# A change to a kernel

A Trainium2 kernel in raw Bass. Each change is traced through the code before it is run; then its result is given, and at the end why.

## The inputs

From the reference program:

~~~python
D_MODEL = 1024
BATCH = 1
SEQ = 512
DEPTH = 1
N_META = 16
BLOCK = 128
LEAD = BLOCK
FOX_HD = 64
FOX_HEADS = D_MODEL // FOX_HD
FOX_W = FOX_HEADS * FOX_HD
RET_HEADS = 4
RET_DK = D_MODEL // (2 * RET_HEADS)
RET_DV = 2 * RET_DK
RET_QK = RET_HEADS * RET_DK
RET_V = RET_HEADS * RET_DV
D_FF = ((8 * D_MODEL // 3 + 127) // 128) * 128
IN_SIZES = (FOX_W, FOX_W, FOX_W, FOX_HEADS, RET_QK, RET_QK, RET_V, RET_V, D_MODEL, D_MODEL)
N_IN = sum(IN_SIZES)
IN_SPLITS = [int(s) for s in np.cumsum(IN_SIZES)[:-1]]
EPS = 1e-6
GN_EPS = 1e-5
ROPE_BASE = 10000.0
FORGET_BIAS_INIT = 3.0
NEG = -1e30
_first_inputs = first_inputs
_narrow_inputs = first_inputs
DEPTH_2 = 2
GRID_W = 64
CTX_LEN = 256
HEAD_DIM = 64
NA_HEADS = 6
NA_WIN_R = 8
NA_WIN_C = 16
SG_GROUPS = 4
SG_CHUNK = 128
GQA_Q_HEADS = 6
GQA_KV_HEADS = 2
Q_BLOCK = 128
ROPE_THETA = 10000.0
D_A = NA_HEADS * HEAD_DIM
D_B = SG_GROUPS * HEAD_DIM
D_C = GQA_Q_HEADS * HEAD_DIM
D_MIX = D_A + D_B + D_C
N_MOD = 6
def setup_inputs(seed=0):
    out = dict(first_inputs(seed))
    for name, value in second_inputs(seed + 1).items():
        if name != "x":
            out[name + "_2"] = value
    return out
def setup_inputs(seed=0):
    import zlib
    import numpy as np
    out = dict(_drawn_inputs(seed))
    spreads = {}
    factors = {'b_mod_2': 4.01,
     'rpb_2': 34.637,
     'b_s_2': 35.327,
     'g_sgu_2': 39.426,
     'g_q_2': 8.0,
     'g_k_2': 8.0,
     'g_out_2': 8.0}
    for name, (base, spread) in spreads.items():
        noise = np.random.default_rng([zlib.crc32(name.encode()), seed]).standard_normal(out[name].shape)
        drawn = base * np.exp(spread * noise) if base else spread * noise
        out[name] = jnp.asarray(drawn.astype(out[name].dtype))
    for name, factor in factors.items():
        out[name] = (out[name] * factor).astype(out[name].dtype)
    return out
~~~

## The kernel

This version passes the check below. Parts that the changes do not touch are left out, as marked.

~~~python
import concourse.bass as bass
from concourse import mybir
import numpy as np
F32 = mybir.dt.float32
F32R = mybir.dt.float32r
BF16 = mybir.dt.bfloat16
U16 = mybir.dt.uint16
ACT = mybir.ActivationFunctionType
ALU = mybir.AluOpType
AX = mybir.AxisListType.X
D = 1024
KT = 8
# ... lines 13 to 22 left out
NW, AHEAD = 4, 1
# ... lines 24 to 33 left out
HEADS = [6, 7, 8, 9, 10, 11, 0, 1, 2, 3, 4, 5]
class Signal:
    def __init__(self, sem, step=1):
        self.sem, self.step, self.n, self.at, self.known = sem, step, 0, {}, False
    def did(self, *keys):
        self.n += self.step
        for k in keys:
            self.at[k] = self.n
        return self.sem, self.step
    def here(self, key):
        self.at[key] = self.n
    def of(self, key):
        return self.sem, self.at[key] if self.known else 0
    def so_far(self):
        return self.sem, self.n
class Counted:
    def then_inc(self, sem, step):
        return self
class Count:
    def matmul(self, *a, **k):
        return Counted()
    def transpose(self, *a, **k):
        return Counted()
    def activation(self, *a, **k):
        return Counted()
    def tensor_tensor(self, *a, **k):
        return Counted()
    def tensor_scalar(self, *a, **k):
        return Counted()
    def scalar_tensor_tensor(self, *a, **k):
        return Counted()
    def tensor_tensor_scan(self, *a, **k):
        return Counted()
    def tensor_reduce(self, *a, **k):
        return Counted()
    def tensor_copy(self, *a, **k):
        return Counted()
    def reciprocal(self, *a, **k):
        return Counted()
    def bn_stats(self, *a, **k):
        return Counted()
    def bn_aggr(self, *a, **k):
        return Counted()
    def memset(self, *a, **k):
        return Counted()
    def dma_start(self, *a, **k):
        return Counted()
    def wait_ge(self, *a, **k):
        return None
    def preload_act_table_set(self, *a):
        return None
class Shared:
    def __init__(self, nc, A, out):
        self.nc, self.A, self.out = nc, A, out
        self.order, self.bank_of, self.slot, self.before, self.opened, self.attends = [], {}, {}, {}, {}, {}
        self.mm = Signal(nc.alloc_semaphore("matmuls"))
        self.hi = Signal(nc.alloc_semaphore("weight_high"))
        self.lo = Signal(nc.alloc_semaphore("weight_low"))
        self.act = Signal(nc.alloc_semaphore("scalar_results"))
        self.dve = Signal(nc.alloc_semaphore("vector_results"))
        self.pool = Signal(nc.alloc_semaphore("pool_results"))
        self.w_in = [Signal(nc.alloc_semaphore(f"weight_in{i}"), 16) for i in range(NW)]
        self.x_in = [Signal(nc.alloc_semaphore(f"x_in{i}"), 16) for i in range(4)]
        self.const_in = Signal(nc.alloc_semaphore("const_in"), 16)
        self.ctx_in = Signal(nc.alloc_semaphore("ctx_in"), 16)
        self.copied = [Signal(nc.alloc_semaphore(f"copied_{x}"), 16) for x in ("high", "low")]
        self.stored = Signal(nc.alloc_semaphore("stored"), 16)
        self.loads = {}
        self.PS = nc.alloc_psum_tensor("PS", [128, 8, 512], F32)
        self.buffers()
        self.plans()
    def signals(self):
        return [self.mm, self.hi, self.lo, self.act, self.dve, self.pool, self.const_in, self.ctx_in,
                *self.copied, self.stored, *self.w_in, *self.x_in, *self.loads.values()]
    def load(self, key):
        if key not in self.loads:
            self.loads[key] = Signal(self.nc.alloc_semaphore("load_" + "_".join(map(str, key))), 16)
        return self.loads[key]
    def at(self, name, shape, dt, offset):
        assert offset % 32 == 0, (name, offset)
        size = 2 if dt in (BF16, U16) else 4
        for s in shape[1:]:
            size *= s
        assert BASE + offset + size <= 229368, (name, offset + size)
        t = self.nc.alloc_sbuf_tensor_at("r_" + name, shape, dt, offset=BASE + offset)
        return t, (offset + size + 31) // 32 * 32
    def buffers(self):
        at = self.at
        self.H, p = at("H", [128, KT, NMETA + TX + TC], F32, 0)
        self.Wf, p = at("Wf", [128, NW, 1024], F32, p)
        self.slots = []
        p = self.weight_slots("base", 3, p)
        self.V, p = at("V", [128, NVEC], F32, p)
        self.CF, p = at("CF", [128, 5, 128], F32, p)
        self.CB, p = at("CB", [128, 2, 128], U16, p)
        self.MOD, p = at("MOD", [128, 2, 48, 2], F32, p)
        self.RS, p = at("RS", [128, 3, 528], F32, p)
        self.SM, p = at("SM", [128, 112], F32, p)
        P0 = p
        self.ONES, self.BLK, self.IDF, self.PRM, self.PAX = (self.CF[:, i, :] for i in range(5))
        self.IDB, self.MSKB = self.CB[:, 0, :].bitcast(BF16), self.CB[:, 1, :].bitcast(BF16)
        self.X1, self.H1, self.H2 = [None, None], [None, None], [None, None]
        self.X1[0], p = at("X1h", [128, 8, T1], F32R, P0)
        self.SQ1, _ = at("SQ1", [128, 8, T1], F32, P0)
        self.XC1, _ = at("XC1", [128, 8, T1], F32, p)
        self.X1[1], P1 = at("X1l", [128, 8, T1], F32R, p)
        self.H1[0], p = at("H1h", [128, 8, T1], F32R, P1)
        self.H1[1], p = at("H1l", [128, 8, T1], F32R, p)
        self.TM1, p = at("TM1", [128, 2, 264], F32, p)
        CR1, _ = at("CR1", [128, 2, 1024], F32, p)
        self.H2[0], p = at("H2h", [128, 8, T1], F32R, P1)
        self.H2[1], p = at("H2l", [128, 8, T1], F32R, p)
        self.TM2, p = at("TM2", [128, 2, 256], F32, p)
        CR2, CR2e = at("CR2", [128, 1024], F32, p)
        self.YT, p = at("YT", [128, 4, 1024], F32, P1)
        self.YB, P2 = at("YB", [128, 8, TX], F32, p)
        self.RQ, p = at("RQ", [128, 4, TX], F32, P2)
        self.RK, p = at("RK", [128, 4, T1], F32, p)
        self.VR, P3 = at("VR", [128, 5, 1024], F32, p)
        self.weight_slots("values", 2, p)
        self.CS, p = at("CS", [128, 2, T1], F32, TOP)
        self.RT, p = at("RT", [128, 2, T1], F32, p)
        self.DT, p = at("DT", [128, 4, T1], F32, P3)
        self.SS, p = at("SS", [128, 2, 5, 128], F32, p)
        self.ST, p = at("ST", [128, 4, 8], F32, p)
        self.AG, p = at("AG", [128, 4, 4, 2], F32, p)
        self.AY, p = at("AY", [128, 2, 4, 4], F32, p)
        self.SG, p = at("SG", [128, 8, 512], F32, p)
        self.Q, p = at("Q", [128, 2, TX], F32, P2)
        self.K, p = at("K", [128, 2, T1], F32, p)
        self.VF, p = at("VF", [128, 5, 1024], F32, p)
        self.SEL, p = at("SEL", [128, 16, 128], U16, p)
        self.CP, p = at("CP", [128, T1], BF16, p)
        self.SQT, p = at("SQT", [128, 2, T1], F32, p)
        self.Pb, p = at("Pb", [128, 1344], F32, p)
# ... lines 169 to 231 left out
    def weight_slots(self, name, n, p):
        h, p = self.at(f"W{name}h", [128, n, 1024], F32R, p)
        l, p = self.at(f"W{name}l", [128, n, 1024], F32R, p)
        for i in range(n):
            self.slots.append((name, h[:, i, :], l[:, i, :]))
# ... lines 237 to 247 left out
    def w_arrived(self, i):
        return self.w_in[i % NW].sem, 16 * (i // NW + 1)
# ... lines 250 to 257 left out
    def plans(self):
# ... lines 259 to 268 left out
        def loaded(i, k):
            return [(self.x_in[2 * i + k // 4], "x"), (self.const_in, "all")]
# ... lines 271 to 297 left out
        self.latent_units = [LatentUnits(self, l) for l in range(2)]
# ... lines 299 to 330 left out
class Norm:
    def __init__(self, p, id, chunks, scale, bias, dst, off, XC, SQ, PA, ready, needs):
        self.id, self.chunks, self.scale, self.bias, self.dst, self.off = id, chunks, scale, bias, dst, off
# ... lines 334 to 363 left out
    def out(self, i, k):
        return [(self.p.pool if k >= 4 else self.p.dve, ("low", self.id, i, k // 4))]
# ... lines 366 to 404 left out
def ret_before(s, c):
    all_ = [(s, c) for s in range(8) for c in range(len(ret_item(s)[2]))]
    n = all_.index((s, c)) - 2
# ... lines 408 to 414 left out
def fox_slot(which, m, i):
    return FOX_ORDER.index((which, m, i)) % 2
def fox_before(which, m, i):
    n = FOX_ORDER.index((which, m, i)) - 2
    return FOX_ORDER[n] if n >= 0 else None
def stacked_fox(p, h):
    return [(p.act, ("sk_twice", h)), (p.pool, ("sq_low", h)), (p.pool, ("sk_low", h)), (p.dve, ("sk_low", h))]
# ... lines 422 to 440 left out
def qk_slot(l, s, c):
    return qk_means(l).index((s, c)) % 2
def qk_before(l, s, c):
    n = qk_means(l).index((s, c)) - 2
# ... lines 445 to 450 left out
def ffn_items(f, lag, gate, others=()):
# ... lines 452 to 458 left out
    for i, x in enumerate(items):
        out.append(x)
        while n < len(others) and n * (len(items) - 24) < (i - 12) * len(others):
            out.append((others[n], 0, None))
# ... lines 463 to 473 left out
def woven(items, chains):
# ... lines 475 to 477 left out
    while pos < len(items) or any(todo):
        due = [j for j in range(len(chains)) if todo[j] and at[j] is not None and at[j] <= t]
        if due:
            j = min(due, key=lambda j: at[j])
            s, took, later = todo[j].pop(0)
            out.append(s)
            if s[0] == "root":
                out.append(("apply", *s[1:]))
# ... lines 486 to 489 left out
        if pos < len(items) and (gate is None or (not todo[gate] and at[gate] is not None and at[gate] <= t)):
            out.append(items[pos][0])
# ... lines 492 to 501 left out
def first_sequence(p):
# ... lines 503 to 505 left out
    items += [(("close", "top"), 0, None), (("open", "values", [(p.mm, ("fo", "f1", 2, 7, 1))]), 0, None)]
    items += [(("rk", s, 0), 2.8, 2) for s in range(4)]
    items.append((("bar", "mix"), 0, 3))
    for s in range(4):
        items.append((("rk", s, 1), 2.8, 3))
        if s >= 2:
            items.append((("radd", s - 2), 0, None))
        if s >= 1:
            items.append((("rturn", s - 1), 0.9, None))
    items.append((("close", "values"), 0, None))
    chains = [(chain([n1], 0), None, 8.0), (chain([n1], 1), None, 11.0)]
    chains += [(chain([n2], c), ends[c], 1.9) for c in (0, 1)]
    return woven(items, chains)
def head_items(l):
    if l == 0:
        return [(s, c) for c in range(3) for s in range(3)]
    return [(2, 0)] + [(s, c) for c in (1, 2) for s in (2, 0, 1)]
def projection_items(l, gate):
    items = []
    heads = head_items(l)
    for n, (s, c) in enumerate(heads):
        if c == 2 and heads[n - 1][1] == 1:
            items.append((("bar", f"x{l}"), 0, gate(2)))
        first = all(x[0] != s for x in heads[:n])
        last = all(x[0] != s for x in heads[n + 1:])
        items.append((("qk", l, s, first, last, c), 2.8, gate(c)))
    return items + [(("tick", l, 1), 0.5, None), (("tick", l, 2), 0.5, None), (("close", "latent"), 0, None)]
def second_sequence(p):
    f, n3, a = p.ffns["f2"], p.norms["n3"], p.norms["a0"]
    items = [(("open", "mixed", [(p.mm, ("branch", 1, 7, 0))]), 0, None)]
    items += [(("wo", m, c), 2.8, None) for m, c in lagged(range(8), 2, 4)]
    ends = [last_of(items, "wo", c, None) for c in (0, 1)]
    items += [(("close", "mixed"), 0, None), (("open", "top", [(p.mm, ("mixout", 7, 1))]), 0, None)]
    items.append((("vectors", 1), 0, None))
    items += ffn_items(f, 4, lambda c: c, mod_steps(1))
    done = last_of(items, "fb", 1, f)
    ends += [last_of(items, "fo", c, f) for c in (0, 1)]
    items += [(("close", "top"), 0, None), (("open", "latent", [(p.mm, ("fo", "f2", 2, 7, 1))]), 0, None)]
    items += projection_items(0, lambda c: 2 + c)
    chains = [(chain([n3], c), ends[c], 1.9) for c in (0, 1)] + [(chain([a], 0), done, 0.0)]
    chains += [(chain([a], c + 1), ends[2 + c], 0.8) for c in (0, 1)]
    return woven(items, chains)
def latent_sequence(p, l):
    f, b, c_, d = p.ffns[f"g{l}"], p.norms[f"b{l}"], p.norms[f"c{l}"], p.norms[f"d{l}"]
    nc = len(f.chunks)
    lag = 2 if nc == 3 else 4
    items = [(("open", "top", p.fence(f"att{l}")), 0, None)]
    items += [(("oo", l, m, c), 2.8, None) for m, c in lagged(range(8), nc, lag)]
    ends = [last_of(items, "oo", c, l) for c in range(nc)]
    items += ffn_items(f, lag, lambda c: c)
    ends += [last_of(items, "fo", c, f) for c in range(nc)]
    chains = [(chain([b, c_], c), ends[c], 0.8) for c in range(nc)]
    items.append((("close", "top"), 0, None))
    if l == 0:
        a = p.norms["a1"]
        items.append((("open", "latent", [(p.mm, ("fo", "g0", 2, 7, 2))]), 0, None))
        items += projection_items(1, lambda c: 3 + c)
        chains += [(chain([d, a], c), ends[nc + c], 0.8) for c in range(nc)]
        return woven(items, chains)
    chains += [(chain([d], c), ends[nc + c], 0.8) for c in range(nc)]
    return woven(items, chains)
def by_columns(x):
    return x.rearrange("p (c r) -> p r c", r=8)
def by_rows(x):
    return x.rearrange("p (r c) -> p r c", c=64)
def key_rows(h):
    return 64 * (h % 2) if h < 6 else 64 * (h % 6 // 3) if h % 3 == 0 else None
def second_keys(p, l, h):
    by = [p.act, p.dve] if h == 6 else p.copied
    return [(by[0], ("sk_twice", l, h)), (by[1], ("sk_low", l, h))]
def key_slot(h):
    return h % 2 if h < 6 else h // 3 % 2
class Unit:
    def __init__(self, n, h, i, half, blocks, ready, out, add=(), bias=None, keys=()):
        self.n, self.h, self.i, self.half, self.blocks, self.ready, self.keys = n, h, i, half, blocks, ready, keys
        self.out, self.add, self.bias, self.hooks, self.head_done = out, add, bias, [], False
class FoxUnits:
    def __init__(self, p):
        self.p, self.id, self.l, self.units, self.joined, self.lag, self.slots = p, "fox", None, [], True, 2, 4
        late = fox_steps(False)
        for h in range(16):
            sel, v = p.SEL[:, h, :].bitcast(BF16), h // 2 * 128
            for i in range(4):
                n = 144 + 128 * i
                a = 16 + 128 * i
                if n > 512:
                    add = [(p.IDB, p.MSKB[:, 0:512 - a], a, 512), (sel, p.CP[:, 0:512], 0, 512),
                           (p.IDB, p.MSKB[:, 512 - a:n - a], 512, n), (sel, p.CP[:, 512:n], 512, n)]
                else:
                    z = max(n, 256)
                    add = [(p.IDB, p.MSKB[:, 0:n - a], a, n), (sel, p.CP[:, 0:z], 0, z)]
                keys = [(0, max(256, min(n, 512)), 0)] + ([(512, n, 512)] if n > 512 else [])
                d = Unit(n, h, i, h % 2,
                         [16 + 128 * j for j in range(i + 1)],
                         stacked_fox(p, h) + [(p.dve, "cumulated")], None, add, None, keys)
                d.head_done = i == 3
                d.hooks = [("fox", *x[1:]) for x in late if x[0] == 4 * h + i]
                self.units.append(d)
    def qk(self, d, a, z):
        p, s, c = self.p, d.h % 2, d.i * 128
        return p.QS[:, s, c:c + 128], p.KS[:, s, a:z], p.KL[:, s, a:z]
    def exps(self, u, a, z):
        o = [0, 144, 416, 816][u % 4]
        return self.p.Pb[:, o + a:o + z]
    def turned(self, d):
        a = 128 * FOX_TURNED[d.i]
        m = 128 * FOX_PLACE.index(d.i)
        return self.p.PT[:, a:a + 128 * (d.i + 1)], self.p.MT[:, m:m + 128]
    def products(self, h):
        p, v = self.p, h * 64
        PT = p.PT
        for j in range(5):
            w = p.VF[:, j + 1, v:v + 64] if j < 4 else p.VF[0:NMETA, 0, v:v + 64]
            if j == 4:
                yield 0, w, p.MT[:, 0:256], 0, 256
                yield 64, w, p.MT[:, 256:512], 0, 256
                continue
            if j == 0:
                yield 0, w, PT[:, 0:256], 0, 256
            else:
                a = 128 * (FOX_TURNED[3] + j)
                yield 0, w, PT[:, a:a + 128], 128, 256
            a = 128 * (FOX_TURNED[1] + j)
            if j < 2:
                yield 64, w, PT[:, a:a + 512].rearrange("p (s x) -> p s x", x=256)[:, :, 0:128], 0, 256
            elif j == 2:
                a = 128 * (FOX_TURNED[2] + j)
                yield 64, w, PT[:, a:a + 128], 128, 256
class LatentUnits:
    def __init__(self, p, l):
        self.p, self.id, self.l, self.PT, self.units, self.joined, self.lag = p, f"l{l}", l, p.PTA, [], False, 2
        self.slots = 3
        self.last, self.out_by = {}, {}
        nz = 6 - 2 * l
        for n, h in enumerate(HEADS):
            kh = h if h < 6 else 3 * (h // 3)
            ready = [(p.dve if h == 6 else p.pool, ("sq_low", l, h)), (p.act, ("sk_high", l, kh)),
                     (p.pool, ("sk_low", l, kh)), *second_keys(p, l, kh)]
            head = []
            for i in range(nz):
                if h < 6:
                    V, half, col = p.VA[:, :, h // 2 * 128:h // 2 * 128 + 128], h % 2, h * 64
                    context = [V[:, 3, :], V[:, 4, :]]
                else:
                    V, half, col = p.VC, (h - 6) // 3, 640 + (h - 6) * 64
                    context = [V[:, 4, :], V[:, 5, :]]
                out, bias = p.OT[:, i, col:col + 64], None
                if i >= 4:
                    m, keys, blocks = 256, [(0, 256, 512)], [(0, 128, context[0]), (128, 128, context[1])]
                elif h >= 6:
                    m, keys = 768, [(0, 512, 0), (512, 768, 512)]
                    blocks = [(128 * j, 128, V[:, j, :]) for j in range(6)]
                else:
                    m, keys = 512, [(0, 256, [0, 64, 192, 256][i]), (256, 512, 512)]
                    blocks = [[(64, 128, V[:, 0, :]), (0, 64, V[0:64, 5, :])],
                              [(0, 128, V[:, 0, :]), (128, 128, V[:, 1, :])],
                              [(0, 128, V[:, 1, :]), (128, 128, V[:, 2, :])],
                              [(64, 128, V[:, 2, :]), (192, 64, V[0:64, 6, :])]][i]
                    blocks = blocks + [(256, 128, context[0]), (384, 128, context[1])]
                    b = 256 * [0, 1, 1, 2][i]
                    bias = p.BR[:, h % 2, b:b + 256]
                head.append(Unit(m, h, i, half, blocks, ready, out, (), bias, keys))
                if h in (5, 11):
                    self.out_by[i, 0 if h == 5 else 2] = len(self.units) + i
            self.units += head
            self.last[h] = len(self.units) - 1
            if h < 5:
# ... lines 673 to 680 stand in the diff
                    if j < 2 * nz:
                        head[i].hooks.append(("squares", j // 2, 1 + j % 2))
            if h == 11:
                head[3].hooks.append(("bias_add", 0))
            if h == 5:
                head[0].hooks.append(("root", 6, 18))
                for i in (1, 2, 3):
                    for j in range(nz)[2 * i - 2:2 * i]:
                        head[i].hooks += [("scale", j, 1), ("scale", j, 2)]
        self.units[nz].hooks.append(("gate_guess",))
        self.units[nz + 1].hooks.append(("gate_root",))
        for i in range(nz):
            self.units[i].hooks.append(("gate_stats", i))
            self.units[nz + 1 + i].hooks.append(("gate_scale", i))
            self.units[nz + 3 + i].hooks.append(("gating", i))
            self.units[nz + 3 + i].hooks.append(("gated", i))
    def qk(self, d, a, z):
        p, s, ks, c = self.p, d.h % 2, key_slot(d.h), d.i * 128
        return p.QSA[:, s, c:c + 128], p.KSA[:, ks, a:z], p.KLA[:, ks, a:z]
    def exps(self, u, a, z):
        return self.p.PbA[:, u % 3, a:z]
class Engine:
    def __init__(self, p):
        self.p = p
    def begin(self, e):
        self.e, self.used, self.next, self.fin, self.tile, self.partial = e, 0, 0, set(), {}, []
    def get(self, name, idx, cols, raw=False):
        i = self.used
        self.used += 1
        if len(self.p.order) == i:
            self.p.order.append((name, idx, cols, raw))
        assert self.p.order[i] == (name, idx, cols, raw)
        self.ahead()
        return i
    def finished(self, i):
        self.fin.add(i)
        self.ahead()
    def ahead(self):
        order, before = self.p.order, self.p.before
        while self.next < len(order) and self.next <= self.used + AHEAD:
            i = self.next
            if not order[i][3]:
                if before[i] is not None and before[i] not in self.fin:
                    return
                self.split(i)
            self.next += 1
    def split(self, i):
        pass
    def bar(self, name):
        self.mark.here(("bar", name))
    def partial_sum(self, N, kind, i):
        n = len(self.partial)
        self.partial.append((kind, N.id, i))
        return n % 3, self.partial[n - 3] if n >= 3 else None
    def run(self, steps):
        for s in steps:
            self.step(*s)
class TensorE(Engine):
# ... lines 739 to 768 left out
    def mm3(self, o, wh, wl, xh, xl, first, last):
        self.e.matmul(o, wh, xh, start=first, stop=False)
        self.e.matmul(o, wh, xl, start=False, stop=False)
        return self.e.matmul(o, wl, xh, start=False, stop=last)
# ... lines 773 to 831 left out
    def tile_item(self, name, idx, kt, X, off, at, key, freed, first, last, ready=None, start=0):
# ... lines 833 to 847 left out
        if last:
# ... lines 849 to 852 left out
    def step(self, what, *a):
# ... lines 854 to 900 left out
        elif what == "qk":
            l, s, first, last, c = a
            N = p.norms[f"a{l}"]
            dst, nm, m, chs, g, mul = qk_item(l, s)
            self.tile_item(f"w2_{nm}", (l, m), 8, p.X2, 16, N.chunks[c], ("qk3", l, s, c),
                           (p.act, ("qk3", l, s, c)), first, last,
# ... lines 907 to 925 left out
        x, before = self.partial_sum(N, kind, i)
# ... lines 927 to 1060 left out
    def attention(self, A):
        n = len(A.units)
        for u in range(n + A.lag + 1):
# ... lines 1064 to 1069 left out
            if not A.joined and u > A.lag:
                self.values(A, u - A.lag - 1)
    def scores(self, A, u):
        p, e = self.p, self.e
        d = A.units[u]
        for hook in d.hooks:
# ... lines 1076 to 1080 left out
        for a, z, k in d.keys:
            extra = [x for x in d.add if a <= x[2] < z]
            q, high, low = A.qk(d, k, k + z - a)
            e.matmul(p.psb2(b, a, z), q, high, start=True, stop=False)
            t = e.matmul(p.psb2(b, a, z), q, low, start=False, stop=not extra)
# ... lines 1086 to 1104 left out
    def values(self, A, u):
        p, e = self.p, self.e
        d = A.units[u]
        b = self.take(("c", A.id, u), (p.dve, ("o", A.id, u)), part="c")
        e.wait_ge(*p.act.of(("pt", A.id, u)))
        n = len(d.blocks)
        for j, (c, r, v) in enumerate(d.blocks):
            t = e.matmul(p.psb(b, 128), A.PT[0:r, u % 2, j * 128:j * 128 + 128], v, start=j == 0, stop=j == n - 1)
        t.then_inc(*p.mm.did(("c", A.id, u)))
# ... lines 1114 to 1186 left out
    def latent_attention(self, l):
        p, e = self.p, self.e
        A = p.latent_units[l]
# ... lines 1190 to 1200 left out
            self.features(p.OT, tiles, (3, 4, 5, 6, 7, 0, 1, 2), ("of", l, ci), lambda f: (p.dve, ("of", l, ci, f)),
                          lambda f: [(p.scaled_by(f)[0], ("scaled", l, tiles[-1], p.scaled_by(f)[1]))])
# ... lines 1203 to 1215 left out
class ScalarE(Engine):
# ... lines 1217 to 1240 left out
    def end_tile(self, name, idx, last):
        if last:
            self.finished(self.tile[name, idx])
    def step(self, what, *a):
        p, e = self.p, self.e
        if what in ("fa", "fb"):
            f, j, c = a
            first, last = f.ends(c)
# ... lines 1249 to 1254 left out
            self.end_tile(f.tag + "_in", idx, last)
        elif what == "fo":
            f, (ci, m), c = a
            first, last = f.ends(c)
            self.begin_tile(f"{f.tag}_out{ci}", (m,), CH[ci][1] * 128, first)
            self.end_tile(f"{f.tag}_out{ci}", (m,), last)
# ... lines 1261 to 1297 left out
        elif what == "qk":
            l, s, first, last, c = a
# ... lines 1300 to 1308 left out
            self.end_tile(f"w2_{nm}", (l, m), last)
# ... lines 1310 to 1313 left out
        x, before = self.partial_sum(N, kind, i)
# ... lines 1315 to 1334 left out
    def guess(self, y, x, eps, key):
        e, act = self.e, self.p.act
        self.log_tables()
        e.activation(y, x, ACT.Ln, bias=self.p.vec("eps", EPS.index(eps))).then_inc(*act.did((*key, "ln")))
# ... lines 1339 to 1347 left out
    def apply(self, N, i):
# ... lines 1349 to 1352 left out
        for g in (0, 1):
# ... lines 1354 to 1363 left out
            e.activation(N.to4(i, g, 0), N.xc4(i, g), ACT.Copy).then_inc(*p.act.did(("high", N.id, i, g)))
# ... lines 1365 to 1478 left out
        before = fox_before(which, m, i)
# ... lines 1480 to 1488 left out
        before = fox_before(which, m, i)
# ... lines 1490 to 1492 left out
    def stack(self, h):
# ... lines 1494 to 1503 left out
        e.activation(p.KS[o:o + 64, s, :], k, ACT.Copy).then_inc(*p.act.did(("sk_twice", h)))
    def attention(self, A):
        self.log_tables()
        n = len(A.units)
        for u in range(n + A.lag):
            if u < n:
                for hook in A.units[u].hooks:
# ... lines 1511 to 1542 left out
    def hook(self, A, f, *a):
        if f == "fox":
            self.fox_step(*a)
        elif f == "queries":
            self.latent_queries(A.l, *a)
        elif f == "keys":
# ... lines 1549 to 1591 left out
            else:
                self.lin_tok("w2_z", l * 2 + s - 14)
            self.tick(l, s)
            if s < 10:
                for c, (c0, n) in enumerate(chs):
                    e.wait_ge(*p.mm.of(("qk", l, s, c)))
                    o, src = p.qk_out(l, s, c), p.psb(p.bank(("qk", l, s, c)), n)
                    if n == 512:
                        o, src = by_columns(o), by_rows(src)
                    e.activation(o, src, ACT.Copy,
                                 scale=mul if g is None else 1.0).then_inc(*p.act.did(("qk", l, s, c)))
            elif s < 14:
                m = s - 10
                e.wait_ge(*p.mm.of(("v", l, m, 0)))
                if m == 3:
                    e.wait_ge(*p.mm.of(("vt", l, 0)))
                e.activation(by_columns(p.VT[:, m % 3, 0:512]), by_rows(p.psb(p.bank(("v", l, m, 0)))),
                             ACT.Copy).then_inc(*p.act.did(("v", l, m, 0)))
            else:
                dst = (p.ZU, p.ZV)[s - 14]
                for i in range(6 - 2 * l):
                    e.wait_ge(*p.mm.of(("z", l, s - 14, i)))
                    self.logs = False
                    e.activation(dst[:, i, :], p.psb(p.bank(("z", l, s - 14, i)), 256), ACT.Gelu_apprx_tanh).then_inc(
                        *p.act.did(("z", l, s - 14, i)))
            if 11 <= s < 15:
                self.value_tiles(l, s - 11)
        self.bar(f"qkv{l}")
    def value_tiles(self, l, m):
        p, e = self.p, self.e
        b = p.bank(("vt", l, m))
        e.wait_ge(*p.mm.of(("vt", l, m)))
        if m == 3:
            e.activation(p.VC[:, 4:6, :], p.psb2(b, 512, 768).rearrange("p (t n) -> p t n", n=128),
                         ACT.Copy).then_inc(*p.act.did(("vt", l, m)))
            return
        e.activation(p.VA[:, 4, m * 128:m * 128 + 128], p.psb2(b, 512, 640), ACT.Copy).then_inc(*p.act.did())
        e.activation(p.VA[0:64, 5:7, m * 128:m * 128 + 128],
                     p.psb2(b, 640, 896, 64).rearrange("p (t n) -> p t n", n=128), ACT.Copy).then_inc(
            *p.act.did(("vt", l, m)))
    def tick(self, l, s):
        for t, f, c in qk_steps(l, s):
            if f == "mean":
                self.head_square(l, t, c)
    def head_square(self, l, s, c):
        p, e = self.p, self.e
        n = qk_item(l, s)[3][c][1]
        e.wait_ge(*p.act.of(("qk", l, s, c)))
        before = qk_before(l, s, c)
        if before:
            e.wait_ge(*p.mm.of(("hm", *before)))
        e.activation(p.SQA[:, qk_slot(l, s, c), 0:n], p.qk_out(l, s, c), ACT.Square).then_inc(
            *p.act.did(("hsq", l, s, c)))
        e.wait_ge(*p.mm.of(("hm", l, s, c)))
        if qk_means(l).index((s, c)) > 0:
            e.wait_ge(*p.dve.of(("hs", l, *qk_means(l)[qk_means(l).index((s, c)) - 1])))
        self.guess(p.RS[:, 1, 0:n], p.psb(p.bank(("hm", l, s, c)), n), 1e-6, ("hguess", l, s, c))
# ... lines 1649 to 1667 stand in the diff
        p, e = self.p, self.e
        nz = 6 - 2 * l
        e.wait_ge(*p.dve.of(("zag", l, nz - 1)))
        self.guess(p.SM[:, 60:60 + nz], p.zvar(l), 1e-6, ("zguess", l))
    def group_squares(self, l, i, g):
        p, e = self.p, self.e
        a, z = GR[g]
        A = p.latent_units[l]
        e.wait_ge(*p.dve.of(("zg", l, i, 3) if g == 1 else ("o", A.id, A.out_by[i, g])))
        if self.sq_last:
            e.wait_ge(*p.act.of(self.sq_last))
        self.sq_last = ("gsq", l, i, g)
        e.activation(p.SQ3[:, 0:z - a], p.OT[:, i, a:z], ACT.Square,
                     accum_out=p.SM[:, 32 + 6 * g + i:33 + 6 * g + i]).then_inc(*p.act.did(("gsq", l, i, g)))
    def group_root(self, l, a, z):
        p, e = self.p, self.e
        e.wait_ge(*p.dve.of(("groot", l, a)))
        self.guess(p.SM[:, 72 + a:72 + z], p.SM[:, 32 + a:32 + z], 0.0, ("ggroup", l, a))
    def group_scale(self, l, i, g):
        p, e = self.p, self.e
        o = p.OT[:, i, GR[g][0]:GR[g][1]]
        e.wait_ge(*p.dve.of(("grecip", l, 6)))
        e.activation(o, o, ACT.Copy, scale=p.SM[:, 72 + 6 * g + i:73 + 6 * g + i]).then_inc(
            *p.act.did(("scaled", l, i, g)))
    def latent_attention(self, l):
        p = self.p
        self.fence(f"qkv{l}")
        self.sq_last = None
        self.latent_queries(l, 6)
        self.latent_keys(l, 6)
        self.latent_second_keys(l, 6)
        self.attention(p.latent_units[l])
        self.bar(f"att{l}")
    def output(self, l):
        p, e = self.p, self.e
        nz = 6 - 2 * l
        self.fence(f"att{l}")
        for i in range(nz):
            self.group_squares(l, i, 0)
        self.group_root(l, 0, 6)
        for ci in (1, 0) if l == 0 else (0,):
            c0, n = QS[l][ci]
            for f in (3, 4, 5, 6, 7, 0, 1, 2):
                e.wait_ge(*p.mm.of(("of", l, ci, f)))
                o, src = p.O[0][:, f, c0 - 16:c0 - 16 + n], p.psb(p.bank(("of", l, ci, f)), n)
                if n == 512 and f not in (3, 4):
                    o, src = by_rows(o), by_columns(src)
                e.activation(o, src, ACT.Copy,
                             scale=p.vec(f"gout{l}", f)).then_inc(*p.act.did(("of_high", l, ci, f)))
    def program(self, e):
        self.begin(e)
        p = self.p
        e.dma_start(p.V[:, :], p.A["vec"]).then_inc(*p.const_in.did())
        e.dma_start(p.CF[:, :, :], p.A["cf"]).then_inc(*p.const_in.did())
        e.dma_start(p.CB[:, :, :], p.A["cb"]).then_inc(*p.const_in.did("all"))
        self.run(p.sequences[0])
        self.retention()
        self.fox()
# ... lines 1726 to 1732 left out
class VectorE(Engine):
# ... lines 1734 to 1754 left out
    def end_tile(self, name, idx, last):
        if last:
            self.finished(self.tile[name, idx])
    def step(self, what, *a):
        p, e = self.p, self.e
        if what in ("fa", "fb"):
            f, j, c = a
            first, last = f.ends(c)
# ... lines 1763 to 1766 left out
            self.end_tile(f.tag + "_in", idx, last)
        elif what == "fo":
            f, (ci, m), c = a
            first, last = f.ends(c)
            self.begin_tile(f"{f.tag}_out{ci}", (m,), CH[ci][1] * 128, first)
            self.residual(f, ci, m, c)
            self.end_tile(f"{f.tag}_out{ci}", (m,), last)
# ... lines 1774 to 1801 left out
        elif what == "qk":
            l, s, first, last, c = a
            nm, m = qk_item(l, s)[1:3]
            self.begin_tile(f"w2_{nm}", (l, m), 1024, first)
            self.end_tile(f"w2_{nm}", (l, m), last)
# ... lines 1807 to 1859 left out
    def apply(self, N, i):
# ... lines 1861 to 1870 left out
        if N.dst is not None:
            e.wait_ge(*p.act.of(("high", N.id, i, 0)))
            e.tensor_tensor(N.to4(i, 0, 1), N.xc4(i, 0), N.to4(i, 0, 0).bitcast(F32), ALU.subtract).then_inc(
                *p.dve.did(("low", N.id, i, 0)))
# ... lines 1875 to 2055 left out
    def stack(self, h):
# ... lines 2057 to 2060 left out
        e.tensor_tensor(p.KL[o:o + 64, s, :], p.K[r0:r0 + 64, m % 2, :], p.KS[r0:r0 + 64, s, :].bitcast(F32),
                        ALU.subtract).then_inc(*p.dve.did(("sk_low", h)))
# ... lines 2063 to 2071 left out
        before = fox_before(which, m, i)
# ... lines 2073 to 2099 left out
    def maximum(self, A, u):
        p, e = self.p, self.e
        d = A.units[u]
        for hook in d.hooks:
# ... lines 2104 to 2158 left out
    def lows(self, src, Y, key, high):
        p, e = self.p, self.e
        for k in range(8):
            e.wait_ge(*p.act.of((*high, k)))
# ... lines 2163 to 2247 left out
    def latent_low_keys(self, l, h):
        p, e = self.p, self.e
        r, s = key_rows(h), key_slot(h)
        o = 64 - r
        e.wait_ge(*p.act.of(("sk_high", l, h)))
        e.tensor_tensor(p.KLA[o:o + 64, s, :], p.head_keys(h), p.KSA[r:r + 64, s, :].bitcast(F32),
                        ALU.subtract).then_inc(*p.dve.did(("sk_low", l, h)))
# ... lines 2255 to 2292 left out
    def latent_attention(self, l):
# ... lines 2294 to 2297 left out
        self.attention(p.latent_units[l])
        self.bar(f"att{l}")
    def output(self, l):
# ... lines 2301 to 2306 left out
        for ci in (1, 0) if l == 0 else (0,):
            c0, n = QS[l][ci]
            for f in (3, 4, 5, 6, 7, 0, 1, 2):
                e.wait_ge(*p.act.of(("of_high", l, ci, f)))
                o = p.O[1][:, f, c0 - 16:c0 - 16 + n]
                high = p.O[0][:, f, c0 - 16:c0 - 16 + n].bitcast(F32)
                src = p.psb(p.bank(("of", l, ci, f)), n)
                if n == 512 and f not in (3, 4):
                    o, high, src = by_rows(o), by_rows(high), by_columns(src)
                e.scalar_tensor_tensor(o, src, p.vec(f"gout{l}", f), high, ALU.mult, ALU.subtract).then_inc(
# ... lines 2317 to 2330 left out
class PoolE(Engine):
# ... lines 2332 to 2366 left out
    def lows(self, N, i):
# ... lines 2368 to 2370 left out
        e.wait_ge(*p.act.of(("high", N.id, i, 1)))
        e.tensor_tensor(N.to4(i, 1, 1), N.xc4(i, 1), N.to4(i, 1, 0).bitcast(F32), ALU.subtract).then_inc(
            *p.pool.did(("low", N.id, i, 1)))
# ... lines 2374 to 2424 left out
    def stack(self, h):
# ... lines 2426 to 2434 left out
        e.tensor_tensor(p.KL[r0:r0 + 64, s, :], p.K[r0:r0 + 64, m % 2, :], p.KS[r0:r0 + 64, s, :].bitcast(F32),
                        ALU.subtract).then_inc(*p.pool.did(("sk_low", h)))
    def attention(self, A):
        for d in A.units:
            for hook in d.hooks:
                self.hook(A, *hook)
    def hook(self, A, f, *a):
        if f == "fox":
            self.fox_step(*a)
        elif f == "queries":
            self.latent_low_queries(A.l, *a)
        elif f == "keys":
# ... lines 2447 to 2481 left out
    def latent_low_keys(self, l, h):
        p, e = self.p, self.e
        if key_rows(h) is not None:
            r, s = key_rows(h), key_slot(h)
            e.wait_ge(*p.act.of(("sk_high", l, h)))
            e.wait_ge(*p.pool.so_far())
            e.tensor_tensor(p.KLA[r:r + 64, s, :], p.head_keys(h), p.KSA[r:r + 64, s, :].bitcast(F32),
                            ALU.subtract).then_inc(*p.pool.did(("sk_low", l, h)))
    def bias_load(self, A, h):
        p, e = self.p, self.e
        if h >= 2:
            e.wait_ge(*p.dve.of(("biased", A.id, A.last[h - 2] - (2 - 2 * A.l))))
# ... lines 2494 to 2496 left out
        b = p.BR[:, h % 2, :]
        e.wait_ge(*p.pool.so_far())
        e.wait_ge(*p.load(("rpb", A.l, h)).of("in"))
        e.wait_ge(*p.load(("bm", A.l)).of("in"))
        e.tensor_tensor(b, b, p.BM[:, :], ALU.add).then_inc(*p.pool.did(("bias", A.id, h)))
    def gate_scale(self, l, i):
        p, e = self.p, self.e
        e.wait_ge(*p.dve.of(("zs", l, i)))
        e.wait_ge(*p.pool.so_far())
        e.wait_ge(*p.load(("gs", l)).of("in"))
        e.tensor_tensor(p.ZV[:, i, :], p.ZV[:, i, :], p.GS[:, :], ALU.mult).then_inc(*p.pool.did(("zn", l, i)))
    def group_scale(self, l, i):
        p, e = self.p, self.e
        o = p.OT[:, i, GR[1][0]:GR[1][1]]
        e.wait_ge(*p.dve.of(("grecip", l, 6)))
        e.wait_ge(*p.pool.so_far())
        e.tensor_scalar(o, o, p.SM[:, 78 + i:79 + i], None, ALU.mult).then_inc(*p.pool.did(("scaled", l, i, 1)))
    def latent_attention(self, l):
        p = self.p
        self.fence(f"qkv{l}")
        self.latent_low_keys(l, 6)
        self.bias_load(p.latent_units[l], 0)
        self.attention(p.latent_units[l])
        self.bar(f"att{l}")
    def program(self, e):
        self.begin(e)
        p = self.p
        for i in range(4):
            e.wait_ge(*p.x_in[i].of("x"))
        self.vectors(0)
        e.dma_start(p.H[:, :, T1:T1 + TC], p.A["ctx"]).then_inc(*p.ctx_in.did("x"))
        self.run(p.sequences[0])
        self.retention()
        self.fox()
        self.bar("m1")
        for l in range(2):
            self.run(p.sequences[1 + l])
            self.projections(l)
            self.latent_attention(l)
        self.run(p.sequences[3])
class SyncE(Engine):
    def weight(self, i):
        p, e = self.p, self.e
        name, idx, cols, raw = p.order[i]
        src = p.A[name]
        for j in idx:
            src = src[j]
        if i >= NW:
            if p.order[i - NW][3]:
                e.wait_ge(*p.dve.of(("w", i - NW)))
            else:
                e.wait_ge(*p.lo.of(i - NW))
        e.dma_start(p.Wf[:, i % NW, 0:cols], src).then_inc(*p.w_in[i % NW].did(i))
    def second_keys(self, l):
        p, e = self.p, self.e
        for n, h in enumerate(HEADS):
            if key_rows(h) is not None and h != 6:
                r, s = key_rows(h), key_slot(h)
                o = 64 - r
                e.wait_ge(*p.act.of(("sk_high", l, h)))
                e.dma_start(p.KSA[o:o + 64, s, :].bitcast(F32), p.KSA[r:r + 64, s, :].bitcast(F32)).then_inc(
                    *p.copied[0].did(("sk_twice", l, h)))
                e.wait_ge(*p.pool.of(("sk_low", l, h)))
                e.dma_start(p.KLA[o:o + 64, s, :].bitcast(F32), p.KLA[r:r + 64, s, :].bitcast(F32)).then_inc(
                    *p.copied[1].did(("sk_low", l, h)))
    def program(self, e):
        self.begin(e)
        p = self.p
        for i in range(4):
            k, (c0, n) = 4 * (i % 2), TWO[i // 2]
            e.dma_start(p.H[:, k:k + 4, c0:c0 + n], p.A["x0"][:, k:k + 4, c0:c0 + n]).then_inc(*p.x_in[i].did("x"))
        for i in range(len(p.order)):
            if i in p.attends:
                self.second_keys(p.attends[i])
            self.weight(i)
        d1 = p.norms["d1"]
        for i, (c0, n) in enumerate(d1.chunks):
            for k in range(0, 8, 2):
                e.wait_ge(*p.act.of(("end", "d1", i, k + 1)))
                e.dma_start(p.out[:, k:k + 2, c0 - 16:c0 - 16 + n], p.H[:, k:k + 2, c0:c0 + n]).then_inc(
                    *p.stored.did("all"))
        e.wait_ge(*p.stored.of("all"))
def build(nc, A, out):
    p = Shared(nc, A, out)
    pe, act, dve, pool, sp = TensorE(p), ScalarE(p), VectorE(p), PoolE(p), SyncE(p)
    pe.program(Count())
    act.program(Count())
    dve.program(Count())
    pool.program(Count())
    sp.program(Count())
    for s in p.signals():
        s.known, s.n = True, 0
    with nc.Block() as block:
        block.sync(sp.program)
        block.gpsimd(pool.program)
        block.scalar(act.program)
        block.tensor(pe.program)
        block.vector(dve.program)
def _window():
    q, j, t = np.arange(128)[:, None, None], np.arange(256)[None, None, :], np.arange(3)[None, :, None]
    cq = np.array([0, 16, 48])[t] + q // 8
    ck = np.array([0, 8, 32])[t] + j // 8
    first = np.clip(cq - 8, 0, 48)
    dr = j % 8 - q % 8 + 7
    dr, dc = np.broadcast_arrays(dr, np.clip(ck - cq + 15, 0, 30))
    return dr, dc, (ck >= first) & (ck < first + 16)
def _consts():
    f = np.float32
    cf = np.zeros((128, 5, 128), f)
    cf[:, 0, :] = 1.0 / 1024
    for a in (0, 64):
        cf[a:a + 64, 1, a:a + 64] = 1.0 / 64
    cf[:, 2, :] = np.eye(128)
    q = np.arange(128)
    cf[(q + 64) % 128, 3, q] = 1.0
    cf[q ^ 16, 4, q] = 1.0
    cb = np.zeros((128, 2, 128), np.uint16)
    cb[q, 0, q] = 0x3F80
    cb[:, 1, :] = np.where(q[None, :] > q[:, None], 0xF14A, 0)
    sel = np.zeros((128, 16, 128), np.uint16)
    for h in range(16):
        for a in (0, 32, 64):
            sel[a + h, h, :] = 0x3F80
    half = 64
    inv = (f(10000.0) ** (-(np.arange(half, dtype=f) / f(half)))).astype(f)
    ang = (np.arange(T1, dtype=f)[None, :] * inv[:, None]).astype(f)
# ... lines 2623 to 2638 left out
def _layout(i):
# ... lines 2640 to 2653 left out
    w = i["w_in"][0]
# ... lines 2655 to 2717 left out
    A = {k[3:]: nc.dram_tensor(k, v.shape, mybir.dt.from_np(v.dtype), kind="ExternalInput").ap()
         for k, v in arrays.items()}
# ... lines 2720 to 2724 left out
~~~

## The check

Each version is built for the chip and then run in the instruction-level simulator with its race detector on. The run must end, and the outputs must be finite and agree with the reference within bounds. A version can fail by a data race, a semaphore race, a deadlock, NaN or inf, wrong values, a read of memory that it has not written, or a refusal by the build. The simulator fills memory that was never written with NaN and refuses most reads of bytes that still belong to an earlier tile. The race detector takes semaphore waits and drains, with what follows from them, as order. Queue order serves between TensorE's matmuls and transposes, except in the row-tile case below; on another engine it does not order a compute instruction's write after an earlier compute instruction's read, whatever the distance. It also counts as data races, when nothing orders them, two engines on one PSUM bank and 32-partition quadrant, reads included; two matmuls from different row tiles of one tiling mode into one bank and quadrant; and two Pool instructions in which different Q7 cores both read or both write the same 16 partitions, the cores being counted from each operand's start partition. A wait on an engine's compute instruction covers its earlier compute instructions. Most reads of SBUF or PSUM bytes last written under another tensor's name are refused, padding included.

## Change 1, to the kernel above

~~~diff
--- before.py
+++ after.py
@@ -673,8 +673,8 @@
                 head[0].hooks.append(("bias_load", h + 1))
                 head[3].hooks.append(("bias_add", h + 1))
             if n < 11:
-                head[0].hooks.append(("queries", HEADS[n + 1]))
-                head[1].hooks.append(("keys", HEADS[n + 1]))
+                head[0].hooks.append(("keys", HEADS[n + 1]))
+                head[1].hooks.append(("queries", HEADS[n + 1]))
             if 1 <= h <= 4:
                 for i in range(4):
                     j = 4 * (h - 1) + i
@@ -1649,19 +1649,21 @@
     def latent_queries(self, l, h):
         p, e = self.p, self.e
         r0, nq = 64 * (h % 2), 768 - 256 * l
-        n = HEADS.index(h)
-        A = p.latent_units[l]
-        if n >= 2:
-            e.wait_ge(*p.mm.of(("a", A.id, A.last[HEADS[n - 2]])))
+        self.free_of(l, h)
         q = (p.QA if h < 6 else p.QC)[r0:r0 + 64, h % 6 // 2, 0:nq]
         e.activation(p.QSA[r0:r0 + 64, h % 2, 0:nq], q, ACT.Copy).then_inc(*p.act.did(("sq_high", l, h)))
     def latent_second_keys(self, l, h):
         p, e = self.p, self.e
         o, s = 64 - key_rows(h), key_slot(h)
         e.activation(p.KSA[o:o + 64, s, :], p.head_keys(h), ACT.Copy).then_inc(*p.act.did(("sk_twice", l, h)))
+    def free_of(self, l, h):
+        n, A = HEADS.index(h), self.p.latent_units[l]
+        if n >= 2:
+            self.e.wait_ge(*self.p.mm.of(("a", A.id, A.last[HEADS[n - 2]])))
     def latent_keys(self, l, h):
         p, e = self.p, self.e
         if key_rows(h) is not None:
+            self.free_of(l, h)
             r, s = key_rows(h), key_slot(h)
             e.activation(p.KSA[r:r + 64, s, :], p.head_keys(h), ACT.Copy).then_inc(*p.act.did(("sk_high", l, h)))
     def gate_guess(self, l):
~~~

### Trace

1. The diff, hunk by hunk.
   - Hook lists in `LatentUnits`: `("keys", HEADS[n + 1])` moves from unit 1 to unit 0 of each head, and `("queries", ...)` from unit 0 to unit 1. ScalarE and Pool, which act on these hooks, are affected.
   - ScalarE `latent_queries`: the inline wait on `("a", A.id, A.last[HEADS[n - 2]])` becomes `self.free_of(l, h)`.
   - ScalarE `latent_keys`: gains the same `free_of` before its write of `KSA[r:r+64, s]`. No buffer, shape or bank changes.

2. Does the key write still come after the last matmul reading its slot? `key_slot` gives heads 6–8 slot 0, heads 9–11 slot 1, then 0,1,2,… slots 0,1,0,….
   - Key 9 (n=3) waits for head 7; slot 1 is idle within this layer.
   - Key 0 (n=6) waits for head 10; slot 0 was last read by head 8.
   - Key 1 (n=7) waits for head 11, the last reader of slot 1.
   - Key 5 (n=11) waits for head 3, the last reader of slot 1.
   The `free_of` in `latent_keys` closes this. Pool's `KLA` write waits for `("sk_high", l, h)`, which follows that wait.

3. Does anything lose its order because `sk_high` no longer implies `sq_high`? TensorE's `ready` names `("sq_low", l, h)`, `sk_high`, `sk_low` and both second-key signals separately. The body of `latent_low_queries` is left out, so its wait on `sq_high` is not visible.

4. Is there a deadlock? At unit 0 of a head, ScalarE waits for the scores of the unit just before, as the old query hook did. Queries at unit 1 still precede the next head's scores by at least three units (nz is 6 or 4). Pool meets keys then queries, in the order ScalarE produces them. `gate_guess` at unit nz now precedes queries for head 8, but its `zag` input comes from hooks at units 0..nz-1. No cycle appears in the printed lines.

5. The remaining consumer of `sk_high` for the moved keys is SyncE `second_keys`. For each of heads 9, 0, 1, …, 5 it does `e.wait_ge(*p.act.of(("sk_high", l, h)))`, then a DMA with `p.copied[0].did(("sk_twice", l, h))`, then waits for pool `sk_low` and issues a DMA on `copied[1]`. All heads share these two semaphores, 16 per DMA. SyncE never waits for its own copies. The Trainium skill (DMA page) states that a DMA's increments come from up to 16 engines finishing independently, so with two DMAs in flight on one semaphore a wait for the first can be filled by the second. Is copy h therefore finished before copy h+1 is issued?

6. Keys 9 then 0, new code: key 0 is written at head 11 unit 0 after `free_of` waits for head 10's last scores. Those scores followed TensorE's wait on `copied` for key 9 (`kh` = 9). Ordered.

7. Keys 0 then 1, new code, l=0. Let `copied[0]` stand at 16 for key 9. Key 0's copy takes it to 32, and head 0's scores wait for 32. Key 1 is now the hook at head 0 unit 0. ScalarE runs `for hook in A.units[u].hooks` at the start of iteration u, ahead of that unit's exponentials. Its `free_of` waits only for head 11's last scores, and head 11 needed key 9, not key 0. So `sk_high` of 1 can fire while key 0's copy is in flight. SyncE's other wait, pool `sk_low` of 0, depends only on `sk_high` of 0 and Pool's own operations, not on the copy. The DMA for key 1 is then issued, and TensorE's wait for 32 can be met by a mixture of both copies' increments.

8. Was this ordered before? Key 1 was at head 0 unit 1, one ScalarE iteration after unit 0. That unit's exponentials need head 0's scores, which wait for key 0's copies. The exponential lines are left out, but unit order likely places them there. The move from unit 1 to unit 0 removes that link. `free_of` reaches back two heads and does not replace it.

9. The same holds for 1→2, 2→3, 3→4 and 4→5, each waiting only for the head before the one whose copy is outstanding, and again in layer 1. `copied[1]` has it too: SyncE's second DMA of the next key waits only for pool `sk_low`, which follows `sk_high`. Data bytes themselves sit in alternate slots, so no direct overwrite arises there.

10. Slot reuse and progress hold. What fails is the ordering of shared DMA increments on `copied`: TensorE's wait for key 0's copies can be satisfied by key 1's. That is a missing order rather than a matter of timing, even if the copies usually land early. A stale read of `KSA` would only follow from this. The forecast is a semaphore race on the copied-keys semaphores.

Verdict before the run: it fails with a semaphore race (chance of passing: 14 in 100).

### Result

The version failed with a semaphore race.

~~~text
SemaphoreRace: SP (I-846) increments semaphore 116:copied_high from 32 to 48 and is not ordered after PE (I-22168)'s wait for it >= 32, which can be met by SP (I-842) (incremented it to 32) and also by this update: on hardware the wait may pass after either.
~~~

## Trying a fix

Step 7 found it: SP (I-842) is key 0's high copy, raising copied_high to 32, I-846 key 1's, raising it to 48, and PE (I-22168) waits for 32. The repair makes SyncE wait for both copies of each key before the next; step 9 needs copied[1] covered too.

~~~diff
--- before.py
+++ after.py
@@ -2562,4 +2562,6 @@
                 e.dma_start(p.KLA[o:o + 64, s, :].bitcast(F32), p.KLA[r:r + 64, s, :].bitcast(F32)).then_inc(
                     *p.copied[1].did(("sk_low", l, h)))
+                e.wait_ge(*p.copied[0].so_far())
+                e.wait_ge(*p.copied[1].so_far())
     def program(self, e):
         self.begin(e)
~~~

Each later increment of either copied semaphore now follows the increments that TensorE's wait counted, so no mixture can fill that wait. The new waits need only copies already issued, so they add no cycle, and the last pair of a layer merely precedes the next weight load. The early keys and later queries stay. What remains is a second fault hidden in left-out query lines or in the reordered hooks. Chance of passing: 88 in 100.

The patched version passed the check.

The pass confirms that waiting in `second_keys` closes the reported race, and no second fault showed; the patched version was not run on a chip. It cures the fault and keeps the new hook order. It gives up overlap between one key's copies and the next key's, and holds the next weight load behind a layer's last pair. A wait before each next DMA on the same semaphore would likely spare that load, but was not run.

## Why change 1 failed

The deciding rule, in the message and in the Trainium skill's DMA page: while a wait is for the first of two DMAs alone, both may not be in flight on one semaphore, since increments of either can fill it. An increment that the wait did not count is safe once it is ordered after the wait, or after the increments that the wait counted.

Before the change, unit 0's exponentials likely put key 1's copies after TensorE's wait for key 0's (lines left out).

A chip is at risk: the DMA page reports stale reads on trn2 from this sharing. This kernel was not run there.

The trace in hindsight. Step 7 decided it, and step 6's ordered case holds. Step 8 rests on left-out exponential lines, and step 3 left open the unseen body of `latent_low_queries`. The patched version keeps the hook order and passes, which settles steps 3 and 4 for the check: no race or deadlock came from it. Step 9's further pairs and `copied[1]` are not named by the message; the patched version waits on both semaphores after every key, and no run tested either wait alone.

To carry over. When a hook that triggers a DMA is moved earlier, check, for every DMA on a shared semaphore that some wait is for without the next one, that the next DMA on it is issued only after that wait, or after the first has completed. A guard on buffer slots reaching two heads back does not by itself order a semaphore shared by every head.
